# Hybrid layer: attention, state-space branch, gates, and a grouped mixture of experts

A Trainium2 kernel in Tile, and a series of changes to it. Each change is traced through the code, then its result is given.

The kernel mixes windowed attention and a state-space branch under sigmoid-like gates, then runs 16 experts on routed tokens. Most matmul operands are split into high and low parts and summed as three products in PSUM. The expert part walks 24 tiles of 128 slots: for each pair of experts, one tile per expert and one shared tile with 64 slots each. `gather` brings token rows from `h2d` into `xg`, `gather_out` brings the same rows of `out` into `og`, `down` adds the expert product, and `scatter` writes the rows back. Dependencies are tracked automatically, except that `access` removes edges on `out` between tiles that hold no two different experts of one group of four.

## The inputs

The reference program's inputs, by name, type and shape:

~~~text
x: float32 [1, 1024, 1024]
mix_norm_gain: float32 [1, 1024]
w_in: float32 [1, 1024, 4096]
b_gate: float32 [1, 2048]
q_gain: float32 [1, 64]
k_gain: float32 [1, 64]
rel_bias: float32 [1, 8, 320]
ssm_lambda_re: float32 [1, 32, 64]
ssm_lambda_im: float32 [1, 32, 64]
ssm_log_step: float32 [1, 32]
ssm_b_re: float32 [1, 32, 64, 16]
ssm_b_im: float32 [1, 32, 64, 16]
ssm_c_re: float32 [1, 32, 16, 64]
ssm_c_im: float32 [1, 32, 16, 64]
ssm_d: float32 [1, 512]
w_glu: float32 [1, 512, 512]
b_glu: float32 [1, 512]
w_branch: float32 [1, 1024, 1024]
w_out: float32 [1, 1024, 1024]
ffn_norm_gain: float32 [1, 1024]
w_group_router: float32 [1, 1024, 4]
group_bias: float32 [1, 4]
w_expert_router: float32 [1, 1024, 16]
expert_bias: float32 [1, 16]
w_e_gate: float32 [1, 16, 1024, 256]
w_e_up: float32 [1, 16, 1024, 256]
w_e_down: float32 [1, 16, 256, 1024]
~~~

## The kernel

This version passes the check below. Parts that the changes do not touch are left out, as marked.

~~~python
import math
from collections import deque
from contextlib import ExitStack
import concourse.bass as bass
import concourse.tile as tile
from concourse import mybir
from concourse._compat import with_exitstack
F32 = mybir.dt.float32
F32R = mybir.dt.float32r
BF = mybir.dt.bfloat16
I32 = mybir.dt.int32
U32 = mybir.dt.uint32
AF = mybir.ActivationFunctionType
OP = mybir.AluOpType
AX = mybir.AxisListType
T = 1024
D = 1024
KB = 8
EPS = 1e-6
BIG = 1e30
NS = 40
NX1 = 7
AH = 3
PRE = (0, 1, 2)
FB, FT, FQ, FP = 4, 1, 2, 1
PR = 1000
@with_exitstack
def hybrid_layer(ctx, tc, a, out, dbg=None):
    nc = tc.nc
    dbg = dbg or {}
    act, dve, pe, pool, sp = nc.scalar, nc.vector, nc.tensor, nc.gpsimd, nc.sync
    const = ctx.enter_context(tc.tile_pool(name="const", bufs=1))
    main = ctx.enter_context(tc.tile_pool(name="main", bufs=NS))
    dram = ctx.enter_context(tc.tile_pool(name="dram", bufs=1, space=bass.MemoryType.DRAM))
    pass
    def s4(shape, dt, name):
        return main.tile(shape, dt, name=name, tag="s4")
    def f(ap):
        return ap.bitcast(F32)
    def r(ap):
        return ap.bitcast(F32R)
    def dump(name, ap):
        if name in dbg:
            sp.dma_start(dbg[name], ap)
    bg = deque()
    NP = [0]
    def pump(n=1):
        if not bg:
            NP[0] += 1
        for _ in range(n):
            while bg:
                try:
                    next(bg[0])
                    break
                except StopIteration:
                    bg.popleft()
    ident = const.tile([128, 128], F32, name="ident")
    iot = const.tile([128, 128], F32, name="iot")
    pool.iota(iot, pattern=[[1, 128]], base=0, channel_multiplier=-1, allow_small_or_imprecise_dtypes=True)
    dve.tensor_scalar(ident, iot, 0.0, None, op0=OP.is_equal)
    nhalf = const.tile([128, 16], F32, name="nhalf")
    dve.memset(nhalf, -0.5)
    gmix = const.tile([128, KB], F32, name="gmix")
    hb = const.tile([128, 16], F32, name="hb")
    hg = const.tile([128, 4], F32, name="hg")
    qg = const.tile([128, 1], F32, name="qg")
    kg = const.tile([128, 1], F32, name="kg")
    small = const.tile([128, 16], F32, name="small")
    ss = const.tile([128, KB], F32, name="ss")
    rs = const.tile([128, KB], F32, name="rs")
    ph0, ph1 = ExitStack(), ExitStack()
    nrm = ph0.enter_context(tc.tile_pool(name="nrm", reuse_waits="tile", bufs=1))
    prm = ph1.enter_context(tc.tile_pool(name="prm", reuse_waits="tile", bufs=1))
    x1 = ph1.enter_context(tc.tile_pool(name="x1", reuse_waits="tile", bufs=NX1))
    ps = ph1.enter_context(tc.tile_pool(name="ps1", reuse_waits="tile", bufs=1, space=bass.MemoryType.PSUM))
    def pst(tag, bufs, n=512, p=128):
        t = ps.tile([128, 512], F32, name=tag, tag=tag, bufs=bufs)
        return t[:p, :n]
    def e4(shape, dt, name):
        return x1.tile(shape, dt, name=name, tag="e4")
    def unit_load(src, c0, name):
        lo = s4([128, KB, 128], F32, name + "r")
        sp.dma_start(lo, src[:, c0:c0 + 128].rearrange("(k p) c -> p k c", p=128))
        return lo
    def split(raw, name, new=None):
        hi = (new or s4)(list(raw.shape), F32R, name + "h")
        lo = (new or s4)(list(raw.shape), F32R, name + "l")
        act.activation(hi, raw, AF.Copy)
        dve.tensor_sub(lo, raw, f(hi))
        return hi, lo
# ... lines 91 to 103 left out
    def norm_x(b):
        junk = e4([128, D], F32, "junk")
        act.activation(junk, xt[b], AF.Square, accum_out=ss[:, b:b + 1])
        dve.tensor_scalar(small[:, b:b + 1], ss[:, b:b + 1], 1.0 / D, EPS, op0=OP.mult, op1=OP.add)
        pool.tensor_tensor(rs[:, b:b + 1], small[:, b:b + 1], nhalf[:, :1], op=OP.pow)
        dve.tensor_scalar(xt[b], xt[b], rs[:, b:b + 1], None, op0=OP.mult)
    def x_transpose(p, b, kb):
        pe.transpose(p[:, b % 4 * 128:b % 4 * 128 + 128], xt[b][:, kb * 128:(kb + 1) * 128], ident)
    def h_out(p, half, kb):
        c = slice(512 * half, 512 * half + 512)
        act.activation(hh[kb][:, c], p, AF.Copy, scale=gmix[:, kb:kb + 1])
        dve.scalar_tensor_tensor(hl[kb][:, c], p, gmix[:, kb:kb + 1], f(hh[kb])[:, c],
                                 op0=OP.mult, op1=OP.subtract)
# ... lines 117 to 125 left out
    with tc.manual_schedule():
# ... lines 127 to 140 left out
        def second(kb):
            p = pst(("tr", "inc")[kb // 2 % 2], 2)
            for b in range(4, 8):
                x_transpose(p, b, kb)
            h_out(p, 1, kb)
        u_unit(0, 2, second)
        uw[3] = split(uw_raw[3], "uw")
        P = {}
        for n, w in (("lstep", 16), ("lre", 16), ("lim", 16)):
            P[n] = prm.tile([128, w], F32, name=n)
# ... lines 151 to 153 left out
        for n in ("bre", "bim", "cre", "cim"):
            if n[0] == "c":
                P[n] = prm.tile([128, 16, 16], F32, name=n)
            sp.dma_start(P[n], a[n])
        tmask = prm.tile([128, 128], F32, name="tmask")
        sp.dma_start(tmask, a["tmask"])
        ztail = prm.tile([128, 128], F32, name="ztail")
        dve.memset(ztail, 0.0)
        dsk = prm.tile([32, 16, 16], F32, name="dsk")
# ... lines 163 to 167 left out
        def pt(name, w=16):
            return prm.tile([128, w], F32, name=name)
# ... lines 170 to 176 left out
        MAGIC = 12582912.0
# ... lines 178 to 184 left out
        PI = 3.1415925
# ... lines 186 to 190 left out
        pw = [prm.tile([128, 16, 9], F32, name=n) for n in ("pwr", "pwi")]
        tq = [pt(f"tq{i}", 64) for i in range(4)]
        def cmul(dst, x, y, w):
            t = [q[:, :16 * w].rearrange("p (n w) -> p n w", w=w) for q in tq]
            dve.tensor_mul(t[0], x[0], y[0])
            dve.tensor_mul(t[1], x[1], y[1])
            dve.tensor_mul(t[2], x[0], y[1])
            dve.tensor_mul(t[3], x[1], y[0])
            dve.tensor_sub(dst[0], t[0], t[1])
            dve.tensor_add(dst[1], t[2], t[3])
        def pc(k0, k1, bc=None):
            v = [q[:, :, k0:k1] for q in pw]
            return [q.to_broadcast([128, 16, bc]) for q in v] if bc else v
# ... lines 204 to 240 left out
        bb = [prm.tile([128, 16, 16], F32, name=n) for n in ("bbr", "bbi")]
# ... lines 242 to 252 left out
        ncim = prm.tile([128, 16, 16], F32, name="ncim")
        dve.tensor_scalar(ncim, P["cim"], -1.0, None, op0=OP.mult)
        dmask = prm.tile([32, 16], F32, name="dmask")
# ... lines 256 to 258 left out
        bbd = prm.tile([128, 2, 4, 32], F32, name="bbd")
# ... lines 260 to 263 left out
    ud = [dram.tile([128, 8, 128], F32, name=f"ud{m}") for m in range(4)]
    gd = [dram.tile([16384 + 128], F32, name=f"gd{m}") for m in range(4)]
    for m in range(4):
        sp.dma_start(gd[m][16384:].rearrange("(p c) -> p c", p=1), ztail[:1])
    yd = [dram.tile([128, 8, 128], F32, name=f"yd{m}") for m in range(4)]
    U, TB, Z = {}, {}, {}
    zd = [dram.tile([128, T], F32, name=f"zd{m}") for m in range(4)]
    ET, YT = {}, {}
    def ssm_e(q):
        sl = slice(4 * q, 4 * q + 4)
        E = s4([128, 2, 4, 128], F32, "E")
# ... lines 275 to 302 left out
    CAW, TW, US = {}, {}, {}
    def ssm_coef(q):
# ... lines 305 to 308 left out
        CA = e4([128, 2, 4, 8, 16], F32, "CA")
# ... lines 310 to 318 left out
        W = e4([128, 2, 4, 16, 8], F32, "W")
# ... lines 320 to 329 left out
    def ssm_wt(q):
        CA, W = CAW[q]
        WT = e4([128, 2, 512], F32, "WT")
# ... lines 333 to 343 left out
    def ssm_taps(q):
        sl = slice(4 * q, 4 * q + 4)
        CA, W = CAW[q]
# ... lines 347 to 357 left out
        G = e4([128, 4, 128], F32, "G")[:32]
# ... lines 359 to 361 left out
    def ssm_u(q):
        Uq = e4([128, 8, 128], F32, "U")
        sp.dma_start(Uq, bass.AP(tensor=ud[q].tensor, offset=ud[q].offset, ap=[[128, 128], [16384, 8], [1, 128]]))
        US[q] = Uq
    def ssm_tt(q):
        Tt = e4([128, 8, 128], F32, "Tt")
        sp.dma_start(Tt, bass.AP(tensor=gd[q].tensor, offset=gd[q].offset, ap=[[16, 128], [2048, 8], [1, 128]]))
        TB[q] = Tt
    def ssm_mask(q):
        pool.tensor_tensor(TB[q], TB[q], tmask[:, None, :].to_broadcast([128, 8, 128]), op=OP.mult)
# ... lines 372 to 387 left out
    def ssm():
# ... lines 389 to 404 left out
        for q in range(4):
# ... lines 406 to 433 left out
            S = e4([128, 2, 4, 128], F32, "S")
# ... lines 435 to 451 left out
            Y = e4([128, 8, 128], F32, "Y")
# ... lines 453 to 511 left out
    def split_next():
        if raws:
            s, t = raws.popleft()
            wts[s].append(split(t, "q"))
            more()
# ... lines 517 to 527 left out
    def norm_qk():
        dst, rn = scale.popleft()
        dst = dst.rearrange("p (h d) -> p h d", h=8)
        dve.tensor_mul(dst, dst, rn[:, :, None].to_broadcast([128, 8, 64]))
    stack, btab, built = {}, {}, set()
    def build_pair(p, half, tag="pt"):
        if half == 0:
            stack[p] = [s4([128, T], F32R, n) for n in ("qh", "ql", "kh", "kl")]
        for w, g in enumerate((qg, kg)):
            hi, lo = stack[p][2 * w:2 * w + 2]
            x = pst(tag, 2)
            for b in range(4):
                pe.transpose(x[:, 128 * b:128 * b + 128],
                             qk[p // 2][2 * half + b // 2][:, b % 2, 256 * w + 128 * (p % 2):256 * w + 128 * (p % 2) + 128],
                             ident)
            c = slice(512 * half, 512 * half + 512)
            act.activation(hi[:, c], x, AF.Copy, scale=g)
            dve.scalar_tensor_tensor(lo[:, c], x, g, f(hi)[:, c], op0=OP.mult, op1=OP.subtract)
            if w:
                built.add((p, half))
            yield
    first = build_pair(0, 0, "tr")
    for s in range(3):
        W = wts[s]
        if s:
            qk[s - 1] = [s4([128, 2, 512], F32, "qk") for _ in range(4)]
        for half in range(2):
# ... lines 555 to 582 left out
            st = nrm.tile([128, 2, 4, 8], F32, name="st", tag="st", bufs=2)
            for j in range(4):
                dst = qk[s - 1][2 * half + j // 2][:, j % 2]
                sq = nrm.tile([128, 512], F32, name="sq", tag="sq", bufs=2)
# ... lines 587 to 593 left out
    def norm_rest():
        yield
        while scale:
            norm_qk()
            yield
# ... lines 599 to 607 left out
    wk = ph2.enter_context(tc.tile_pool(name="wk", reuse_waits="tile", bufs=1))
    ps = ph2.enter_context(tc.tile_pool(name="ps2", reuse_waits="tile", bufs=1, space=bass.MemoryType.PSUM))
    yah, yal = [], []
    def load_bias(h):
        t = wk.tile([128, 640], F32, name="bias", tag="bias", bufs=4)
        sp.dma_start(t, a["bias"][h])
        btab[h] = t
    gtd = dram.tile([len(PRE), 128, T], F32, name="gtd")
    def gate_load(m):
        t = s4([128, KB, 128], F32, "gr")
        sp.dma_start(t, a["w_in"][:, 2048 + 128 * m:2176 + 128 * m].rearrange("(k p) c -> p k c", p=128))
        return t
    def gates():
        for j, m in enumerate(PRE):
# ... lines 622 to 630 left out
            for half in range(2):
# ... lines 632 to 639 left out
                gt = wk.tile([128, 512], F32, name="gt", tag="gt", bufs=2)
# ... lines 641 to 643 left out
    gate = gates()
    def fill(n):
        for _ in range(n):
            next(gate, None)
# ... lines 648 to 656 left out
    SM, PT, OV = {}, {}, {}
# ... lines 658 to 660 left out
    def do_qk(n):
        p, i = divmod(n, 8)
        nk = min(i + 1, 5)
        k0 = 128 * (i + 1 - nk)
        S = [ps.tile([128, 2, 512], F32, name=f"S{o}", tag=f"S{o}", bufs=1) for o in range(2)]
        nh, w = (2, 320) if nk == 5 else (1, 128 * nk)
        Qh, Ql, Kh, Kl = stack[p]
        for m, (qt, kt) in enumerate(((Qh, Kh), (Qh, Kl), (Ql, Kh))):
            for x in range(nh):
                for o in range(2):
                    r = slice(64 * o, 64 * o + 64)
                    pe.matmul(S[o][:, x, :w], qt[r, 128 * i:128 * i + 128], kt[r, k0 + w * x:k0 + w * x + w],
                              start=(m == 0), stop=(m == 2))
        SM[n] = (S, nh, w)
    def do_softmax(n):
        p, i = divmod(n, 8)
        S, nh, w = SM.pop(n)
        c0 = 640 - nh * w
        sm = wk.tile([128, 4], F32, name="sum", tag="sum", bufs=3)
        prs = []
        for o in range(2):
            sb = wk.tile([128, 640], F32, name="sb", tag="sb", bufs=5)
            mx = wk.tile([128, 1], F32, name="mx", tag="mx", bufs=4)
            dve.tensor_tensor_reduce(sb[:, :nh * w].rearrange("p (x w) -> p x w", x=nh), S[o][:, :nh, :w],
                                     btab[2 * p + o][:, c0:].rearrange("p (x w) -> p x w", x=nh),
                                     -1.0, BIG * 10, OP.add, OP.min, mx)
            act.activation(sb[:, :nh * w], sb[:, :nh * w], AF.Exp, bias=mx, scale=-1.0,
                           accum_out=sm[:, o:o + 1])
            prs.append(sb)
        for o in range(2):
            dve.reciprocal(sm[:, 2 + o:3 + o], sm[:, o:o + 1])
            dve.tensor_scalar(prs[o][:, :nh * w], prs[o][:, :nh * w], sm[:, 2 + o:3 + o], None, op0=OP.mult)
        PT[n] = prs
    def do_tr(n):
        i = n % 8
        nk = min(i + 1, 5)
        prs = PT.pop(n)
        pt = wk.tile([128, 1280], F32, name="pt", tag="pt", bufs=2)
        blocks = [(o, k) for o in range(2) for k in range(nk)]
        for c in range(0, 2 * nk, 4):
            part = blocks[c:c + 4]
            x = pst("pt", 2)
            for j, (o, k) in enumerate(part):
                pe.transpose(x[:, 128 * j:128 * j + 128], prs[o][:, 128 * k:128 * k + 128], ident)
            act.activation(pt[:, 128 * c:128 * (c + len(part))], x[:, :128 * len(part)], AF.Copy)
        PT[n] = pt
    def do_pv(n):
        p, i = divmod(n, 8)
        nk = min(i + 1, 5)
        pt = PT.pop(n)
        if i % 4 == 0:
            OV[0] = pst("o", 1)
        ov = OV[0]
        for j in range(nk):
            for o in range(2):
                r = slice(64 * o, 64 * o + 64)
                kb = i + 1 - nk + j
                pe.matmul(ov[r, 128 * (i % 4):128 * (i % 4) + 128],
                          vv[kb // 2][:, kb % 2, 128 * p + 64 * o:128 * p + 64 * o + 64],
                          pt[:, 128 * (nk * o + j):128 * (nk * o + j) + 128], start=(j == 0), stop=(j == nk - 1))
        if i == 0:
            yah[p] = s4([128, T], F32R, "yah")
            yal[p] = s4([128, T], F32R, "yal")
        if i % 4 == 3:
            c = slice(128 * i - 384, 128 * i + 128)
            act.activation(yah[p][:, c], ov, AF.Copy)
            dve.tensor_sub(yal[p][:, c], ov, f(yah[p])[:, c])
        if i == 7 and "yat" in dbg:
            sp.dma_start(dbg["yat"][128 * p:128 * p + 128], f(yah[p]))
            sp.dma_start(dbg["yal"][128 * p:128 * p + 128], f(yal[p]))
    for h in range(2):
        load_bias(h)
    NI = 32
    fill(FB)
    for n in range(-2, NI):
        if n >= 0 and n % 8 == (2 if n < 8 else 0) and n // 8 + 1 < 4:
            for half in range(2):
                bg.append(build_pair(n // 8 + 1, half))
            for h in range(2):
                load_bias(2 * (n // 8) + 2 + h)
        if n == 24:
            for q in range(4):
                Z[q] = s4([128, T], F32, "z")
                sp.dma_start(Z[q], zd[q])
        if n + 2 < NI:
            while ((n + 2) // 8, (n + 2) % 8 // 4) not in built:
                pump()
            do_qk(n + 2)
            fill(FQ if n < 0 else FP)
        if n == -1:
            for _ in build_pair(0, 1):
                pass
        if 0 <= n + 1 < NI:
            do_tr(n + 1)
            fill(FT)
        if n + 2 < NI:
            do_softmax(n + 2)
        if n >= 0:
            do_pv(n)
            fill(FT)
            pump(2 if n < 8 else 1)
        if n == NI - 3:
            fu0 = gate_load(units[0][1])
        if n == NI - 2:
            fu0 = split(fu0, "fu")
    for _ in gate:
        pass
    while bg:
        pump()
# ... lines 770 to 772 left out
    tp = ph3.enter_context(tc.tile_pool(name="tp", reuse_waits="tile", bufs=1))
    xp = ph3.enter_context(tc.tile_pool(name="xp", reuse_waits="tile", bufs=8))
    ps = ph3.enter_context(tc.tile_pool(name="ps3", reuse_waits="tile", bufs=1, space=bass.MemoryType.PSUM))
    def h512(name):
        return tp.tile([128, 512], F32, name=name, tag=name, bufs=2)
    def x4(shape, dt, name):
        return xp.tile(shape, dt, name=name, tag="x4")
    def half_unit_load(src, r0, c0):
        t = tp.tile([128, 4, 128], F32, name="hur", tag="hur", bufs=2)
        sp.dma_start(t, src[r0:r0 + 512, c0:c0 + 128].rearrange("(k p) c -> p k c", p=128))
        return t
    def half_unit_split(t):
        w = x4([128, 2, 4, 128], F32R, "hu")
        act.activation(w[:, 0], t, AF.Copy)
        dve.tensor_sub(w[:, 1], t, f(w)[:, 0])
        return w[:, 0], w[:, 1]
    def full_unit_load(c0):
        lo = x4([128, KB, 128], F32, "fur")
        sp.dma_start(lo, a["w_in"][:, c0:c0 + 128].rearrange("(k p) c -> p k c", p=128))
        return lo
    def full_unit_split(lo):
        return split(lo, "fu", x4)
    def proj(w, xh, xl, nk):
        p = [pst("mm", 8) for _ in range(2)]
        wh, wl = w
        for kb in range(nk):
            for n, (ww, hx) in enumerate(((wh, xh), (wh, xl), (wl, xh))):
                for half in range(2):
                    pe.matmul(p[half], ww[:, kb], hx[kb][:, 512 * half:512 * half + 512],
                              start=(kb == 0 and n == 0), stop=(kb == nk - 1 and n == 2))
        return p
    def u_load(u):
        if u[0] == "g":
            return full_unit_load(2048 + 128 * u[1])
        if u[0] == "b":
            return half_unit_load(a["w_branch"], 512 * u[1], 128 * u[2])
        return half_unit_load(a["w_glu"], 0, 128 * u[1])
    def u_split(u, t):
        return full_unit_split(t) if u[0] == "g" else half_unit_split(t)
    raw, spl = {1: u_load(units[1])}, {0: fu0}
    zh, zl = [], []
# ... lines 814 to 817 left out
    def out_load(n):
        for kb in range(len(wor), len(wor) + n):
            wor.append(x4([128, D], F32, "wor"))
            sp.dma_start(wor[kb], a["w_out"][128 * kb:128 * kb + 128])
    def out_split(n):
        for kb in range(len(woh), len(woh) + n):
            woh.append(s4([128, D], F32R, "woh"))
            wol.append(s4([128, D], F32R, "wol"))
            act.activation(woh[kb], wor[kb], AF.Copy)
            (pool if kb % 2 else dve).tensor_tensor(wol[kb], wor[kb], f(woh[kb]), op=OP.subtract)
    for n, u in enumerate(units):
# ... lines 829 to 867 left out
        else:
            m = u[2]
            tg = tgs.pop(8 * u[1] + m)
            if u[1] == 0:
                p = proj(w, yah, yal, 4)
                am[m] = s4([128, T], F32, "am")
                for half in range(2):
                    c = slice(512 * half, 512 * half + 512)
                    dve.scalar_tensor_tensor(am[m][:, c], tg[half], 1.0, p[half], op0=OP.add, op1=OP.mult)
            else:
                p = proj(w, ysh, ysl, 4)
                mh.append(s4([128, T], F32R, "mh"))
                ml.append(s4([128, T], F32R, "ml"))
                for half in range(2):
                    c = slice(512 * half, 512 * half + 512)
                    t = h512("t")
                    dve.scalar_tensor_tensor(t, tg[half], 1.0, p[half], op0=OP.add, op1=OP.mult)
                    (pool if m < 7 else dve).tensor_tensor(t, t, am[m][:, c], op=OP.add)
                    act.activation(mh[m][:, c], t, AF.Copy)
                    dve.tensor_sub(ml[m][:, c], t, f(mh[m])[:, c])
                am.pop(m)
# ... lines 889 to 892 left out
    RAW = {}
    def load_expert(e):
# ... lines 895 to 901 left out
        for k in range(2):
            t = s4([128, D], F32, "w2r")
            sp.dma_start(t, a["wed"][e, 128 * k:128 * k + 128])
            t2.append(t)
        return t1, t2
    out_split(2)
    ph3.close()
    ph4 = ExitStack()
    rt = ph4.enter_context(tc.tile_pool(name="rt", reuse_waits="tile", bufs=1))
    xp = ph4.enter_context(tc.tile_pool(name="xp4", reuse_waits="tile", bufs=7))
    ps = ph4.enter_context(tc.tile_pool(name="ps4", reuse_waits="tile", bufs=1, space=bass.MemoryType.PSUM))
    h2d = dram.tile([T, D], F32, name="h2d")
    def rtile(name, shape, dt=F32, bufs=1):
        return rt.tile(shape, dt, name=name, tag=name, bufs=bufs)
    grow = x4([128, D], F32, "grow")
    sp.dma_start(grow, bass.AP(tensor=a["gffn"].tensor, offset=a["gffn"].offset, ap=[[0, 128], [1, D]]))
    rbias = rtile("rbias", [128, 24])
    sp.dma_start(rbias, bass.AP(tensor=a["rbias"].tensor, offset=a["rbias"].offset, ap=[[0, 128], [1, 24]]))
    gT = rtile("gT", [128, KB])
    sp.dma_start(gT, a["gffnT"])
    wr = rtile("wr", [128, KB, 24])
    sp.dma_start(wr, a["w_router"])
    dve.tensor_mul(wr, wr, gT[:, :, None].to_broadcast([128, KB, 24]))
    i144 = rtile("i144", [128, 144])
    pool.iota(i144, pattern=[[1, 144]], base=0, channel_multiplier=0, allow_small_or_imprecise_dtypes=True)
    thr = rtile("thr", [128, 2, 2, 4])
    dve.memset(thr[:, :, 0], 191.5)
    dve.memset(thr[:, :, 1], 127.5)
    thr = thr.rearrange("p a b e -> p (a b e)")
    eoff = rtile("eoff", [128, 16])
    pool.iota(eoff, pattern=[[1152, 16]], base=0, channel_multiplier=0, allow_small_or_imprecise_dtypes=True)
    dve.tensor_add(thr, thr, eoff)
    tok1 = rtile("tok1", [128, 8])
    pool.iota(tok1, pattern=[[128, 8]], base=1, channel_multiplier=1, allow_small_or_imprecise_dtypes=True)
    tri = rtile("tri", [128, 128], BF)
    dve.tensor_scalar(tri, iot, 0.0, None, op0=OP.is_gt)
    ones = rtile("ones", [128, 128], BF)
    dve.memset(ones, 1.0)
    cum = rtile("cum", [128, 16], BF)
    dve.tensor_scalar(cum, eoff, 1.0 / 128, None, op0=OP.mult)
    slot = ps.tile([128, 288], F32, name="slot", tag="slot", bufs=1)
    sq2, rs2 = rtile("sq2", [128, 16]), rtile("rs2", [128, 8])
    X1, X1T, LG, CH = {}, {}, {}, {}
    def x1_transpose(b, hf):
        if hf == 0:
            X1T[b] = x4([128, KB, 128], F32, "x1T")
        p = pst("tr", 2)
        for i in range(4):
            kb = 4 * hf + i
            pe.transpose(p[:, 128 * i:128 * i + 128], X1[b][:, 128 * kb:128 * kb + 128], ident)
        act.activation(X1T[b][:, 4 * hf:4 * hf + 4].rearrange("p k c -> p (k c)"), p, AF.Copy)
    def logits(b, hf):
        if hf == 0:
            LG[b] = pst("lg", 2)
        for kb in range(4 * hf, 4 * hf + 4):
            pe.matmul(LG[b][:, :24], X1T[b][:, kb], wr[:, kb], start=(kb == 0), stop=(kb == 7))
    def choose(b):
        X1T.pop(b)
        lg = rtile("lg", [128, 24], bufs=2)
        w = rtile("w", [128, 64], bufs=2)
        ix = rtile("ix", [128, 16], U32, bufs=2)
        g8, e8 = w[:, 0:8], w[:, 8:16]
        gi, ei, pen = w[:, 16:17], w[:, 18:20], w[:, 20:24]
# ... lines 965 to 981 left out
        OH = rtile("OH", [128, 2, 16], bufs=2)
        dve.tensor_tensor(OH, i144[:, None, :16].to_broadcast([128, 2, 16]),
                          ei[:, :, None].to_broadcast([128, 2, 16]), op=OP.is_equal)
        mk = rtile("mk", [128, 16], BF, bufs=2)
        dve.tensor_add(mk, OH[:, 0], OH[:, 1])
        dve.tensor_scalar(w1, e2, 1.0, gs, op0=OP.add, op1=OP.mult)
        dve.reciprocal(wk2[:, 0:1], w1)
        dve.tensor_mul(wk2[:, 1:2], wk2[:, 0:1], e2)
        CH[b] = (OH, mk, wk2)
        return last
    def place(b):
        OH, mk, wk2 = CH.pop(b)
        r = LG.pop(b)[:, 32:48]
        pe.matmul(r, tri, mk, start=True, stop=False, skip_group_check=True)
        pe.matmul(r, ones, cum, start=False, stop=True, skip_group_check=True)
        rk = rtile("rk", [128, 32], bufs=2)
        up, rk = rk[:, :16], rk[:, 16:]
        dve.tensor_tensor(up, r, thr, op=OP.is_gt)
# ... lines 1000 to 1008 left out
        LR = []
        for kx in range(2):
            L = rtile("L", [128, 128], bufs=4)
            R = rtile("R", [128, 2, 144], bufs=4)
# ... lines 1013 to 1017 left out
    def slots(b):
        for kx, (L, R) in enumerate(CH.pop(b)):
            pe.matmul(slot, L, R.rearrange("p a c -> p (a c)"), start=(b == 0 and kx == 0),
                      stop=(b == 7 and kx == 1), skip_group_check=True)
    def norm(b):
        dve.tensor_scalar(small[:, b:b + 1], sq2[:, 2 * b:2 * b + 1], sq2[:, 2 * b + 1:2 * b + 2], 1.0 / D,
                          op0=OP.add, op1=OP.mult)
        dve.tensor_scalar(small[:, b:b + 1], small[:, b:b + 1], EPS, None, op0=OP.add)
        pool.tensor_tensor(rs2[:, b:b + 1], small[:, b:b + 1], nhalf[:, :1], op=OP.pow)
    def h2_store(b):
        h2 = x4([128, D], F32, "h2")
        act.activation(h2, X1[b], AF.Copy, scale=rs2[:, b:b + 1])
        pool.tensor_tensor(h2, h2, grow, op=OP.mult)
        sp.dma_start(h2d[128 * b:128 * b + 128], h2)
        X1.pop(b)
    for b in range(8):
        xr = X1[b] = x4([128, D], F32, "xr")
        sp.dma_start(xr, a["x"][128 * b:128 * b + 128])
        tsl = slice(128 * b, 128 * b + 128)
        for half in range(2):
            c = slice(512 * half, 512 * half + 512)
            p = pst("mm", 3)
            for kb in range(KB):
                pe.matmul(p, mh[kb][:, tsl], woh[kb][:, c], start=(kb == 0), stop=False)
                pe.matmul(p, mh[kb][:, tsl], wol[kb][:, c], start=False, stop=False)
                pe.matmul(p, ml[kb][:, tsl], woh[kb][:, c], start=False, stop=(kb == 7))
                if half == 0 and b:
                    if kb == 3:
# ... lines 1046 to 1072 left out
    h2_store(7)
    idx = const.tile([128, 144], I32, name="idx")
    gh = const.tile([128, 144], F32, name="gh")
    idr = const.tile([128, 8], I32, name="idr")
    ghr = const.tile([128, 8], F32, name="ghr")
    te = rtile("te", [128, 144])
    sl = rtile("sl", [128, 288])
    slr = rtile("slr", [128, 2, 2, 4])
    ter = rtile("ter", [128, 8])
    dve.tensor_scalar(te, slot[:, :144], 0.0, 4096.0, op0=OP.is_equal, op1=OP.mult)
    dve.scalar_tensor_tensor(idx, slot[:, :144], -1.0, te, op0=OP.add, op1=OP.add)
    dve.tensor_copy(sl, slot)
    dve.tensor_scalar(gh, sl[:, 144:], 0.5, None, op0=OP.mult)
    s6 = sl.rearrange("p (w g h e c) -> p w g h e c", w=2, g=2, h=2, e=4)
    for w in range(2):
        dve.tensor_add(slr[:, w], s6[:, w, :, 0, :, 1], s6[:, w, :, 1, :, 1])
    slf = slr.rearrange("p w g e -> p w (g e)")
    dve.tensor_scalar(ter, slf[:, 0], 0.0, 4096.0, op0=OP.is_equal, op1=OP.mult)
    dve.scalar_tensor_tensor(idr, slf[:, 0], -1.0, ter, op0=OP.add, op1=OP.add)
    last_dve = dve.tensor_scalar(ghr, slf[:, 1], 0.5, None, op0=OP.mult)
    cntp = pst("lg", 2)
    pe.matmul(cntp[:, :16], ones, cum, start=True, stop=True)
    cnt = const.tile([128, 17], F32, name="cnt")
    cnti = const.tile([128, 17], I32, name="cnti")
    dve.tensor_sub(cnt[:, :16], cntp[:, :16], eoff)
    dve.tensor_scalar(cnt[:, :16], cnt[:, :16], 1.0 / 128, 127.5 / 128, op0=OP.mult, op1=OP.add)
    dve.tensor_scalar(cnt[:, :16], cnt[:, :16], MAGIC, None, op0=OP.add)
# ... lines 1100 to 1109 left out
    sm = ph5.enter_context(tc.tile_pool(name="sm", reuse_waits="tile", bufs=1))
    ps = ph5.enter_context(tc.tile_pool(name="ps5", reuse_waits="tile", bufs=1, space=bass.MemoryType.PSUM))
    xg = [sm.tile([128, D], F32, name=f"xg{i}") for i in range(3)]
    og = [sm.tile([128, D], F32, name=f"og{i}") for i in range(3)]
    pairs = [(8 * g + e, 8 * g + e + 4) for e in range(4) for g in range(2)]
    WT = {}
    split_q = deque()
    def split_expert(e):
        WT[e] = ([], [])
        for i, t in enumerate(RAW[e][0]):
            WT[e][0].append(split(t, "w1"))
            yield
        for t in RAW[e][1]:
            WT[e][1].append(split(t, "w2"))
            yield
    tiles = []
    for a_, b_ in pairs:
        for e in (a_, b_):
            tiles.append(((e,), idx[:, 9 * e:9 * e + 1], gh[:, 9 * e:9 * e + 1]))
        i = 4 * (a_ // 8) + a_ % 4
        tiles.append(((a_, b_), idr[:, i:i + 1], ghr[:, i:i + 1]))
    XT, HID = {}, {}
    acc = []
    def gather(n):
        return pool.indirect_dma_start(out=xg[n % 3], out_offset=None, in_=h2d,
                                in_offset=bass.IndirectOffsetOnAxis(ap=tiles[n][1], axis=0),
                                bounds_check=T - 1, oob_is_err=False)
    def access(n, ins):
        for m, o in acc:
            if m != n and not any(x // 4 == y // 4 and x != y for x in tiles[m][0] for y in tiles[n][0]):
                tc.declare_no_dep(ins.ins, o.ins, reason="other rows of the output")
        acc.append((n, ins))
    def gather_out(n):
        access(n, pool.indirect_dma_start(
            out=og[n % 3], out_offset=None, in_=out,
            in_offset=bass.IndirectOffsetOnAxis(ap=tiles[n][1], axis=0),
            bounds_check=T - 1, oob_is_err=False))
    def scatter(n):
        access(n, pool.indirect_dma_start(
            out=out, out_offset=bass.IndirectOffsetOnAxis(ap=tiles[n][1], axis=0),
            in_=og[n % 3], in_offset=None, bounds_check=T - 1, oob_is_err=False))
    def xpose(n):
        both = len(tiles[n][0]) == 2
        hi = s4([128, KB, 128], F32 if both else F32R, "xT" if both else "xh")
        lo = None if both else s4([128, KB, 128], F32R, "xl")
        for hf in range(2):
            p = pst("tr", 2)
            for i in range(4):
                kb = 4 * hf + i
                pe.transpose(p[:, 128 * i:128 * i + 128], xg[n % 3][:, 128 * kb:128 * kb + 128], ident)
            c = hi[:, 4 * hf:4 * hf + 4].rearrange("p k c -> p (k c)")
            act.activation(c, p, AF.Copy)
            if lo is not None:
                dve.tensor_sub(lo[:, 4 * hf:4 * hf + 4].rearrange("p k c -> p (k c)"), p, f(c))
        XT[n] = (hi, lo)
    def gate_up(n, mid, step):
        es, _, gcol = tiles[n]
        hi, lo = XT.pop(n)
        p = pst("h", 2)
        for kb in range(KB):
            if lo is None:
                for i, e in enumerate(es):
                    c = slice(64 * i, 64 * i + 64)
                    pe.matmul(p[c], hi[:, kb, c], RAW[e][0][kb // 2][:, kb % 2], start=(kb == 0), stop=(kb == 7))
            else:
                wh, wl = [t[:, kb % 2] for t in WT[es[0]][0][kb // 2]]
                pe.matmul(p, hi[:, kb], wh, start=(kb == 0), stop=False)
                pe.matmul(p, hi[:, kb], wl, start=False, stop=False)
                pe.matmul(p, lo[:, kb], wh, start=False, stop=(kb == 7))
            if kb == 3:
                mid()
            if kb % 2:
                step()
        t = sm.tile([128, 512], F32, name="sil", tag="sil", bufs=2)
        act.activation(t[:, :256], p[:, :256], AF.Tanh, scale=0.5)
        dve.scalar_tensor_tensor(t[:, :256], t[:, :256], 1.0, p[:, :256], op0=OP.add, op1=OP.mult)
        dve.scalar_tensor_tensor(t[:, 256:], t[:, :256], gcol, p[:, 256:], op0=OP.mult, op1=OP.mult)
        HID[n] = t
    def hid_t(n):
        both = len(tiles[n][0]) == 2
        t = HID.pop(n)
        p = pst("ht", 1, n=256)
        for i in range(2):
            pe.transpose(p[:, 128 * i:128 * i + 128], t[:, 256 + 128 * i:384 + 128 * i], ident)
        hi = sm.tile([128, 256], F32 if both else F32R, name="hif" if both else "hih",
                     tag="hif" if both else "hih", bufs=1 if both else 2)
        lo = None
        act.activation(hi, p, AF.Copy)
        if not both:
            lo = sm.tile([128, 256], F32R, name="hil", tag="hil", bufs=2)
            dve.tensor_sub(lo, p, f(hi))
        HID[n] = (hi, lo)
    def down(n, step):
        es = tiles[n][0]
        hi, lo = HID.pop(n)
        for half in range(2):
            c = slice(512 * half, 512 * half + 512)
            p = pst("y", 2)
            for k in range(2):
                ks = slice(128 * k, 128 * k + 128)
                if lo is None:
                    for i, e in enumerate(es):
                        pe.matmul(p[64 * i:64 * i + 64], hi[:, 128 * k + 64 * i:128 * k + 64 * i + 64],
                                  RAW[e][1][k][:, c], start=(k == 0), stop=(k == 1))
                else:
                    wh, wl = WT[es[0]][1][k]
                    pe.matmul(p, hi[:, ks], wh[:, c], start=(k == 0), stop=False)
                    pe.matmul(p, hi[:, ks], wl[:, c], start=False, stop=False)
                    pe.matmul(p, lo[:, ks], wh[:, c], start=False, stop=(k == 1))
            dve.tensor_add(og[n % 3][:, c], p, og[n % 3][:, c])
            step()
        scatter(n)
    NT = len(tiles)
    seq = [e for p in pairs for e in p]
    for e in seq[:2]:
        if e not in RAW:
            RAW[e] = load_expert(e)
    for n in range(2):
        pool.memset(xg[n], 0.0)
        last = gather(n)
    with tc.issue_after(last.ins):
        for t in xg[2:] + og:
            pool.memset(t, 0.0)
    with tc.issue_after(last_act.ins), tc.issue_after(last_dve.ins):
        parts = split_expert(seq[0])
        for _ in range(4):
            next(parts)
        xpose(0)
        for _ in parts:
            pass
    for n in range(NT + 1):
        if n < NT:
            es = tiles[n][0]
            i = seq.index(es[0])
            if n % 3 == 0:
                bg.append(split_expert(seq[i + 1]))
            if n % 3 < 2 and i + 2 < 16:
                RAW[seq[i + 2]] = load_expert(seq[i + 2])
            if n % 3 == 2 and i + 2 < 16:
                bg.append(split_expert(seq[i + 2]))
            if n + 2 < NT:
                gather(n + 2)
            gather_out(n)
            if n + 1 < NT:
                xpose(n + 1)
            gate_up(n, (lambda: hid_t(n - 1)) if n else (lambda: None), pump)
        else:
            hid_t(n - 1)
        if n:
            down(n - 1, pump)
        while bg:
            pump()
    ph5.close()
    ph6 = ExitStack()
    sm = ph6.enter_context(tc.tile_pool(name="ov", reuse_waits="tile", bufs=1))
    ps = ph6.enter_context(tc.tile_pool(name="ps6", reuse_waits="tile", bufs=1, space=bass.MemoryType.PSUM))
    idd = dram.tile([128, 144], I32, name="idd")
    ghd = dram.tile([128, 144], F32, name="ghd")
# ... lines 1268 to 1270 left out
    with tc.If(most > 2):
        for e in range(16):
            mine = nc.values_load(cnti[0:1, e:e + 1], min_val=0, max_val=9)
            with tc.If(mine > 2):
                t1, t2 = load_expert(e)
                with tc.For_i(2, mine) as j:
                    xo = sm.tile([128, D], F32, name="xo")
                    yo = sm.tile([128, D], F32, name="yo")
                    io = sm.tile([128, 1], I32, name="io")
                    go = sm.tile([128, 1], F32, name="go")
                    sp.dma_start(io, idd[:, bass.ds(j + 9 * e, 1)])
                    sp.dma_start(go, ghd[:, bass.ds(j + 9 * e, 1)])
                    dve.memset(xo, 0.0)
                    dve.memset(yo, 0.0)
                    off = bass.IndirectOffsetOnAxis(ap=io[:, :1], axis=0)
                    pool.indirect_dma_start(out=xo, out_offset=None, in_=h2d, in_offset=off,
                                            bounds_check=T - 1, oob_is_err=False)
                    pool.indirect_dma_start(out=yo, out_offset=None, in_=out, in_offset=off,
                                            bounds_check=T - 1, oob_is_err=False)
                    xT = s4([128, KB, 128], F32, "xT")
                    for hf in range(2):
                        p = pst("tr", 2)
                        for i in range(4):
                            kb = 4 * hf + i
                            pe.transpose(p[:, 128 * i:128 * i + 128], xo[:, 128 * kb:128 * kb + 128], ident)
                        act.activation(xT[:, 4 * hf:4 * hf + 4].rearrange("p k c -> p (k c)"), p, AF.Copy)
                    p = pst("h", 1)
                    for kb in range(KB):
                        pe.matmul(p, xT[:, kb], t1[kb // 2][:, kb % 2], start=(kb == 0), stop=(kb == 7))
                    t = sm.tile([128, 512], F32, name="so")
# ... lines 1301 to 1306 left out
                    ht = sm.tile([128, 256], F32, name="ho")
                    act.activation(ht, p, AF.Copy)
                    for half in range(2):
                        c = slice(512 * half, 512 * half + 512)
# ... lines 1311 to 1313 left out
                        dve.tensor_add(yo[:, c], p, yo[:, c])
                    pool.indirect_dma_start(out=out, out_offset=off, in_=yo, in_offset=None,
                                            bounds_check=T - 1, oob_is_err=False)
    ph6.close()
def _layout(i):
    import numpy as np
    def g(n):
        return np.asarray(i[n])[0]
    def pair(v):
        return v.reshape(16, 2, 64, -1).transpose(1, 2, 0, 3).reshape(128, 16, -1)
    def swap(v):
        return v.reshape(4, 8, 16, -1).transpose(0, 2, 1, 3).reshape(512, -1)
    q, k = np.arange(128)[:, None], np.arange(640)[None, :]
    hidden = ((q < 64) & (k >= 576)) | ((q >= 64) & (k < 64))
    d = np.broadcast_to(g("ssm_d").reshape(16, 2, 1, 16), (16, 2, 16, 16))
    o = {
        "x": g("x"),
        "gmix": g("mix_norm_gain").reshape(8, 128).T,
        "w_in": g("w_in"),
        "bgate": g("b_gate").reshape(16, 128).T,
        "qg": np.tile(g("q_gain"), 2)[:, None],
        "kg": np.tile(g("k_gain"), 2)[:, None],
        "bias": np.where(hidden[None], np.float32(-BIG), g("rel_bias")[:, np.clip(512 + q - k, -63, 256) + 63]),
        "lstep": pair(np.repeat(g("ssm_log_step")[:, None], 64, 1))[:, :, 0],
        "lre": pair(g("ssm_lambda_re"))[:, :, 0],
        "lim": pair(g("ssm_lambda_im"))[:, :, 0],
        "bre": pair(g("ssm_b_re")),
        "bim": pair(g("ssm_b_im")),
        "cre": pair(g("ssm_c_re").transpose(0, 2, 1)),
        "cim": pair(g("ssm_c_im").transpose(0, 2, 1)),
        "dsk": d.transpose(1, 2, 0, 3).reshape(32, 16, 16),
        "tmask": ((16 * (np.arange(128) % 8))[:, None] + np.arange(128) < 128).astype(np.float32),
        "bglu": swap(g("b_glu")[:, None]).reshape(4, 128).T,
        "w_glu": swap(swap(g("w_glu")).T).T,
        "w_branch": np.concatenate([g("w_branch")[:512], swap(g("w_branch")[512:])]),
        "w_out": g("w_out"),
        "gffn": g("ffn_norm_gain"),
        "gffnT": g("ffn_norm_gain").reshape(8, 128).T,
        "w_router": np.concatenate([g("w_group_router"), np.zeros((D, 4), np.float32), g("w_expert_router")], 1
                                   ).reshape(8, 128, 24).transpose(1, 0, 2),
        "rbias": np.concatenate([g("group_bias"), np.full(4, -BIG, np.float32), g("expert_bias")]),
        "weg": g("w_e_gate"),
        "weu": g("w_e_up"),
        "wed": g("w_e_down"),
    }
    return {n: np.ascontiguousarray(v) for n, v in o.items()}
def kernel(**inputs):
    import concourse.bacc as _bacc
    import concourse.tile as _tile
    from concourse import mybir as _mybir
    from concourse.bass_utils import run_bass_kernel_spmd as _run
    nc = _bacc.Bacc("TRN2", target_bir_lowering=False, num_devices=1)
    arrays, a = {}, {}
    for name, v in _layout(inputs).items():
        arrays[f"in_{name}"] = v
        a[name] = nc.dram_tensor(f"in_{name}", v.shape, _mybir.dt.from_np(v.dtype), kind="ExternalInput").ap()
    out = nc.dram_tensor("out_y", (T, D), F32, kind="ExternalOutput").ap()
    with _tile.TileContext(nc, schedule_with_timeline_sim=True) as tc:
        hybrid_layer(tc, a, out)
    r = _run(nc, [arrays], core_ids=[0])
    return r.results[0]["out_y"].reshape(1, T, D)
~~~

## The check

Each version is built for the chip and then run in the instruction-level simulator with its race detector on. The run must end, and the outputs must be finite and agree with the reference within bounds. A version can fail by a data race (a PSUM bank conflict among them), a semaphore race, a deadlock, NaN or inf, wrong values, a read of memory that it has not written, or a refusal by the build. The simulator fills memory that was never written with NaN and refuses most reads of bytes that still belong to an earlier tile. Tile gives a tile its slot at its first write; tiles of one tag take their slots in the order in which the code first writes them, while other ready work may be reordered; a deadlock over slots is found when the kernel is built.

## Change 1, to the kernel above

~~~diff
--- before.py
+++ after.py
@@ -21,8 +21,10 @@
 NS = 40
 NX1 = 7
 AH = 3
-PRE = (0, 1, 2)
-FB, FT, FQ, FP = 4, 1, 2, 1
+PRE = (0, 1, 2, 4)
+FB, FQ = 4, 2
+LIGHT, HEAVY, TAIL = (1, 1, 1), (0, 0, 1), (2, 2, 2)
+SH = 2
 PR = 1000
 @with_exitstack
 def hybrid_layer(ctx, tc, a, out, dbg=None):
@@ -738,6 +740,7 @@
                 bg.append(build_pair(n // 8 + 1, half))
             for h in range(2):
                 load_bias(2 * (n // 8) + 2 + h)
+        steps = TAIL if n + 2 >= NI else LIGHT if (n + SH) % 8 < 4 else HEAVY
         if n == 24:
             for q in range(4):
                 Z[q] = s4([128, T], F32, "z")
@@ -746,18 +749,18 @@
             while ((n + 2) // 8, (n + 2) % 8 // 4) not in built:
                 pump()
             do_qk(n + 2)
-            fill(FQ if n < 0 else FP)
+            fill(FQ if n < 0 else steps[0])
         if n == -1:
             for _ in build_pair(0, 1):
                 pass
         if 0 <= n + 1 < NI:
             do_tr(n + 1)
-            fill(FT)
+            fill(steps[1])
         if n + 2 < NI:
             do_softmax(n + 2)
         if n >= 0:
             do_pv(n)
-            fill(FT)
+            fill(steps[2])
             pump(2 if n < 8 else 1)
         if n == NI - 3:
             fu0 = gate_load(units[0][1])
@@ -933,6 +936,16 @@
     dve.tensor_add(thr, thr, eoff)
     tok1 = rtile("tok1", [128, 8])
     pool.iota(tok1, pattern=[[128, 8]], base=1, channel_multiplier=1, allow_small_or_imprecise_dtypes=True)
+    trash = rtile("trash", [128, 144])
+    trash2 = rtile("trash2", [128, 8])
+    pool.iota(trash, pattern=[[128, 4], [0, 36]], base=T + 1, channel_multiplier=1,
+              allow_small_or_imprecise_dtypes=True)
+    pool.iota(trash2, pattern=[[128, 2], [0, 4]], base=T + 513, channel_multiplier=1,
+              allow_small_or_imprecise_dtypes=True)
+    nothing = x4([128, D], F32, "nothing")
+    pool.memset(nothing, 0.0)
+    for i in range(6):
+        sp.dma_start(out[T + 128 * i:T + 128 * i + 128], nothing)
     tri = rtile("tri", [128, 128], BF)
     dve.tensor_scalar(tri, iot, 0.0, None, op0=OP.is_gt)
     ones = rtile("ones", [128, 128], BF)
@@ -1079,7 +1092,7 @@
     sl = rtile("sl", [128, 288])
     slr = rtile("slr", [128, 2, 2, 4])
     ter = rtile("ter", [128, 8])
-    dve.tensor_scalar(te, slot[:, :144], 0.0, 4096.0, op0=OP.is_equal, op1=OP.mult)
+    dve.scalar_tensor_tensor(te, slot[:, :144], 0.0, trash, op0=OP.is_equal, op1=OP.mult)
     dve.scalar_tensor_tensor(idx, slot[:, :144], -1.0, te, op0=OP.add, op1=OP.add)
     dve.tensor_copy(sl, slot)
     dve.tensor_scalar(gh, sl[:, 144:], 0.5, None, op0=OP.mult)
@@ -1087,7 +1100,7 @@
     for w in range(2):
         dve.tensor_add(slr[:, w], s6[:, w, :, 0, :, 1], s6[:, w, :, 1, :, 1])
     slf = slr.rearrange("p w g e -> p w (g e)")
-    dve.tensor_scalar(ter, slf[:, 0], 0.0, 4096.0, op0=OP.is_equal, op1=OP.mult)
+    dve.scalar_tensor_tensor(ter, slf[:, 0], 0.0, trash2, op0=OP.is_equal, op1=OP.mult)
     dve.scalar_tensor_tensor(idr, slf[:, 0], -1.0, ter, op0=OP.add, op1=OP.add)
     last_dve = dve.tensor_scalar(ghr, slf[:, 1], 0.5, None, op0=OP.mult)
     cntp = pst("lg", 2)
@@ -1216,7 +1229,7 @@
                     pe.matmul(p, hi[:, ks], wh[:, c], start=(k == 0), stop=False)
                     pe.matmul(p, hi[:, ks], wl[:, c], start=False, stop=False)
                     pe.matmul(p, lo[:, ks], wh[:, c], start=False, stop=(k == 1))
-            dve.tensor_add(og[n % 3][:, c], p, og[n % 3][:, c])
+            act.activation(og[n % 3][:, c], p, AF.Copy)
             step()
         scatter(n)
     NT = len(tiles)
@@ -1228,8 +1241,7 @@
         pool.memset(xg[n], 0.0)
         last = gather(n)
     with tc.issue_after(last.ins):
-        for t in xg[2:] + og:
-            pool.memset(t, 0.0)
+        pool.memset(xg[2], 0.0)
     with tc.issue_after(last_act.ins), tc.issue_after(last_dve.ins):
         parts = split_expert(seq[0])
         for _ in range(4):
@@ -1249,7 +1261,6 @@
                 bg.append(split_expert(seq[i + 2]))
             if n + 2 < NT:
                 gather(n + 2)
-            gather_out(n)
             if n + 1 < NT:
                 xpose(n + 1)
             gate_up(n, (lambda: hid_t(n - 1)) if n else (lambda: None), pump)
@@ -1367,8 +1378,8 @@
     for name, v in _layout(inputs).items():
         arrays[f"in_{name}"] = v
         a[name] = nc.dram_tensor(f"in_{name}", v.shape, _mybir.dt.from_np(v.dtype), kind="ExternalInput").ap()
-    out = nc.dram_tensor("out_y", (T, D), F32, kind="ExternalOutput").ap()
+    out = nc.dram_tensor("out_y", (T + 768, D), F32, kind="ExternalOutput").ap()
     with _tile.TileContext(nc, schedule_with_timeline_sim=True) as tc:
         hybrid_layer(tc, a, out)
     r = _run(nc, [arrays], core_ids=[0])
-    return r.results[0]["out_y"].reshape(1, T, D)
+    return r.results[0]["out_y"][:T].reshape(1, T, D)
~~~

The change adds a fourth gate to `PRE`, reschedules `fill`, points empty slots at new zeroed rows of `out`, drops the `gather_out` calls, and fills `og` by an `act` copy. Two things are to be checked: whether each token row of `out` still ends as its earlier contents plus every expert's share after `scatter`, and whether `trash` and `trash2` give empty slots only indices outside the token rows.

In the kernel above `gather_out(n)` copies the tile's rows of `out` into `og[n % 3]`, `down` adds `p` to them, and `scatter` writes the sum back. Here `down` ends in `act.activation(og[n % 3][:, c], p, AF.Copy)`, so both 512-column halves hold the expert product alone. The printed `scatter` is unchanged: it names `in_=og[n % 3]` and no compute operation, so it is a plain store. Every token row it reaches is replaced. A token has two slots (`for kx in range(2)`), so where both lie in the 24 tiles the second store also erases the first share. Such a row ends as one expert's share, without its earlier contents.

An empty slot has 0 in `slot`, so its index is the trash value minus 1. From `trash` that is T + 128·a + p with a from 0 to 3, rows 1024 to 1535. From `trash2` it is rows 1536 to 1791. All lie above `bounds_check=T - 1` and are dropped, so the padding holds. `og` and `xg` are written before they are read, so the run ends, with wrong token rows.

Verdict: it gives wrong values.

Result: the version gave wrong values.

~~~text
output 0 (1, 1024, 1024): relative error 7.093e-01 (under 2e-2 is asked for); farthest at (0, 511, 470): 5.777670958195813e-05 for 149.361572265625
~~~

## Change 2, to the kernel above

~~~diff
--- before.py
+++ after.py
@@ -1367,8 +1367,8 @@
     for name, v in _layout(inputs).items():
         arrays[f"in_{name}"] = v
         a[name] = nc.dram_tensor(f"in_{name}", v.shape, _mybir.dt.from_np(v.dtype), kind="ExternalInput").ap()
-    out = nc.dram_tensor("out_y", (T, D), F32, kind="ExternalOutput").ap()
+    out = nc.dram_tensor("out_y", (T + 128, D), F32, kind="ExternalOutput").ap()
     with _tile.TileContext(nc, schedule_with_timeline_sim=True) as tc:
         hybrid_layer(tc, a, out)
     r = _run(nc, [arrays], core_ids=[0])
-    return r.results[0]["out_y"].reshape(1, T, D)
+    return r.results[0]["out_y"][:T].reshape(1, T, D)
~~~

The change declares `out` with 128 extra rows after the first `T` and returns only the first `T` rows. Two things are to be checked: whether every indirect DMA on `out` still reaches only token rows under `bounds_check=T - 1`, and whether nothing in the kernel or the returned slice depends on the contents of rows `T` and up.

`out_y` grows from 1024 to 1152 rows of 1024 values, and a row still starts at its index times D, so rows 0 to 1023 keep their places. The printed indirect DMAs on `out` are `gather_out`, `scatter` and the two in the `tc.For_i(2, mine)` loop. Each carries `bounds_check=T - 1`, which is 1023, with `oob_is_err=False`. `tok1` holds 1 to 1024 and the index subtracts 1, which gives 0 to 1023. An empty slot has `te` at 4096 and index 4095, above 1023, so it is skipped. The limit names T and not the height of the tensor, so no index from 1024 to 1151 is admitted either.

No printed line writes the rows from T up. A skipped partition of `gather_out` leaves `og` as it was: the zeros of `pool.memset(t, 0.0)` or data from an earlier tile, never padding. `gather` reads `h2d`, a separate tensor of T rows. `["out_y"][:T]` then keeps 1024 × 1024 values, exactly what `reshape(1, T, D)` needs, and leaves the padding out.

Verdict: it passes the check.

Result: the version passed the check.

## Change 3, on top of change 2

~~~diff
--- before.py
+++ after.py
@@ -21,8 +21,10 @@
 NS = 40
 NX1 = 7
 AH = 3
-PRE = (0, 1, 2)
-FB, FT, FQ, FP = 4, 1, 2, 1
+PRE = (0, 1, 2, 4)
+FB, FQ = 4, 2
+LIGHT, HEAVY, TAIL = (1, 1, 1), (0, 0, 1), (2, 2, 2)
+SH = 2
 PR = 1000
 @with_exitstack
 def hybrid_layer(ctx, tc, a, out, dbg=None):
@@ -738,6 +740,7 @@
                 bg.append(build_pair(n // 8 + 1, half))
             for h in range(2):
                 load_bias(2 * (n // 8) + 2 + h)
+        steps = TAIL if n + 2 >= NI else LIGHT if (n + SH) % 8 < 4 else HEAVY
         if n == 24:
             for q in range(4):
                 Z[q] = s4([128, T], F32, "z")
@@ -746,18 +749,18 @@
             while ((n + 2) // 8, (n + 2) % 8 // 4) not in built:
                 pump()
             do_qk(n + 2)
-            fill(FQ if n < 0 else FP)
+            fill(FQ if n < 0 else steps[0])
         if n == -1:
             for _ in build_pair(0, 1):
                 pass
         if 0 <= n + 1 < NI:
             do_tr(n + 1)
-            fill(FT)
+            fill(steps[1])
         if n + 2 < NI:
             do_softmax(n + 2)
         if n >= 0:
             do_pv(n)
-            fill(FT)
+            fill(steps[2])
             pump(2 if n < 8 else 1)
         if n == NI - 3:
             fu0 = gate_load(units[0][1])
@@ -933,6 +936,16 @@
     dve.tensor_add(thr, thr, eoff)
     tok1 = rtile("tok1", [128, 8])
     pool.iota(tok1, pattern=[[128, 8]], base=1, channel_multiplier=1, allow_small_or_imprecise_dtypes=True)
+    trash = rtile("trash", [128, 144])
+    trash2 = rtile("trash2", [128, 8])
+    pool.iota(trash, pattern=[[128, 4], [0, 36]], base=T + 1, channel_multiplier=1,
+              allow_small_or_imprecise_dtypes=True)
+    pool.iota(trash2, pattern=[[128, 2], [0, 4]], base=T + 513, channel_multiplier=1,
+              allow_small_or_imprecise_dtypes=True)
+    nothing = x4([128, D], F32, "nothing")
+    pool.memset(nothing, 0.0)
+    for i in range(6):
+        sp.dma_start(out[T + 128 * i:T + 128 * i + 128], nothing)
     tri = rtile("tri", [128, 128], BF)
     dve.tensor_scalar(tri, iot, 0.0, None, op0=OP.is_gt)
     ones = rtile("ones", [128, 128], BF)
@@ -1079,7 +1092,7 @@
     sl = rtile("sl", [128, 288])
     slr = rtile("slr", [128, 2, 2, 4])
     ter = rtile("ter", [128, 8])
-    dve.tensor_scalar(te, slot[:, :144], 0.0, 4096.0, op0=OP.is_equal, op1=OP.mult)
+    dve.scalar_tensor_tensor(te, slot[:, :144], 0.0, trash, op0=OP.is_equal, op1=OP.mult)
     dve.scalar_tensor_tensor(idx, slot[:, :144], -1.0, te, op0=OP.add, op1=OP.add)
     dve.tensor_copy(sl, slot)
     dve.tensor_scalar(gh, sl[:, 144:], 0.5, None, op0=OP.mult)
@@ -1087,7 +1100,7 @@
     for w in range(2):
         dve.tensor_add(slr[:, w], s6[:, w, :, 0, :, 1], s6[:, w, :, 1, :, 1])
     slf = slr.rearrange("p w g e -> p w (g e)")
-    dve.tensor_scalar(ter, slf[:, 0], 0.0, 4096.0, op0=OP.is_equal, op1=OP.mult)
+    dve.scalar_tensor_tensor(ter, slf[:, 0], 0.0, trash2, op0=OP.is_equal, op1=OP.mult)
     dve.scalar_tensor_tensor(idr, slf[:, 0], -1.0, ter, op0=OP.add, op1=OP.add)
     last_dve = dve.tensor_scalar(ghr, slf[:, 1], 0.5, None, op0=OP.mult)
     cntp = pst("lg", 2)
@@ -1139,15 +1152,10 @@
             if m != n and not any(x // 4 == y // 4 and x != y for x in tiles[m][0] for y in tiles[n][0]):
                 tc.declare_no_dep(ins.ins, o.ins, reason="other rows of the output")
         acc.append((n, ins))
-    def gather_out(n):
-        access(n, pool.indirect_dma_start(
-            out=og[n % 3], out_offset=None, in_=out,
-            in_offset=bass.IndirectOffsetOnAxis(ap=tiles[n][1], axis=0),
-            bounds_check=T - 1, oob_is_err=False))
     def scatter(n):
         access(n, pool.indirect_dma_start(
             out=out, out_offset=bass.IndirectOffsetOnAxis(ap=tiles[n][1], axis=0),
-            in_=og[n % 3], in_offset=None, bounds_check=T - 1, oob_is_err=False))
+            in_=og[n % 3], in_offset=None, compute_op=OP.add, bounds_check=T + 767, oob_is_err=True))
     def xpose(n):
         both = len(tiles[n][0]) == 2
         hi = s4([128, KB, 128], F32 if both else F32R, "xT" if both else "xh")
@@ -1228,8 +1236,7 @@
         pool.memset(xg[n], 0.0)
         last = gather(n)
     with tc.issue_after(last.ins):
-        for t in xg[2:] + og:
-            pool.memset(t, 0.0)
+        pool.memset(xg[2], 0.0)
     with tc.issue_after(last_act.ins), tc.issue_after(last_dve.ins):
         parts = split_expert(seq[0])
         for _ in range(4):
@@ -1249,7 +1256,6 @@
                 bg.append(split_expert(seq[i + 2]))
             if n + 2 < NT:
                 gather(n + 2)
-            gather_out(n)
             if n + 1 < NT:
                 xpose(n + 1)
             gate_up(n, (lambda: hid_t(n - 1)) if n else (lambda: None), pump)
@@ -1367,7 +1373,7 @@
     for name, v in _layout(inputs).items():
         arrays[f"in_{name}"] = v
         a[name] = nc.dram_tensor(f"in_{name}", v.shape, _mybir.dt.from_np(v.dtype), kind="ExternalInput").ap()
-    out = nc.dram_tensor("out_y", (T + 128, D), F32, kind="ExternalOutput").ap()
+    out = nc.dram_tensor("out_y", (T + 768, D), F32, kind="ExternalOutput").ap()
     with _tile.TileContext(nc, schedule_with_timeline_sim=True) as tc:
         hybrid_layer(tc, a, out)
     r = _run(nc, [arrays], core_ids=[0])
~~~

The change reworks the gate schedule, gives empty slots zeroed rows in six blocks past `T`, removes `gather_out` and the `og` memsets, and makes `scatter` accumulate. Two things are to be checked: whether scatters freed by `declare_no_dep` share no row of `out`, padding rows included, and whether `og[n % 3]` holds defined, correct contents when `tensor_add` in `down` reads it.

`access` frees tiles that hold no two different experts of one group of four; the diff leaves that test for token rows alone. For padding, tile `(e,)` reads column 9·e of `idx`, whose block is 9·e // 36 = e // 4, so its rows are T + 128·(e // 4) + p. Freed single tiles have different experts' groups and so different blocks. They end at row 1535, and `trash2` starts the shared tiles at 1536, one block per `a_ // 8`. Shared tiles inside one such block hold different experts of one group and keep their edge. `T + 767` admits the last row, so freed scatters share no padding.

`og` is made by `sm.tile`, which writes nothing. Its earlier writers, the memset over `xg[2:] + og` and `gather_out`, are both gone. `dve.tensor_add(og[n % 3][:, c], p, og[n % 3][:, c])` still takes it as an input. The loop at n = 1 calls `down(0, pump)`, whose half 0 reads `og[0]` before any line has written it, and the check refuses that read. From n = 3 the add would also carry in the share of tile n − 3, but that read comes later.

Verdict: it reads memory that it has not written, or goes out of bounds.

Result: the version read memory that it had not written, or went out of bounds.

~~~text
RuntimeError: Attempt to read data for sbuf tensor og0_7011 (id: 821) accessed memory that's potentially conflicting with
  - grow_5828 (line 782, id: 666)
  - sl_6977 (line 918, id: 813)
  - slr_6978 (line 918, id: 814)
  - ter_6979 (line 918, id: 815)
~~~

## Change 4, on top of change 2

~~~diff
--- before.py
+++ after.py
@@ -21,8 +21,10 @@
 NS = 40
 NX1 = 7
 AH = 3
-PRE = (0, 1, 2)
-FB, FT, FQ, FP = 4, 1, 2, 1
+PRE = (0, 1, 2, 4)
+FB, FQ = 4, 2
+LIGHT, HEAVY, TAIL = (1, 1, 1), (0, 0, 1), (2, 2, 2)
+SH = 2
 PR = 1000
 @with_exitstack
 def hybrid_layer(ctx, tc, a, out, dbg=None):
@@ -738,6 +740,7 @@
                 bg.append(build_pair(n // 8 + 1, half))
             for h in range(2):
                 load_bias(2 * (n // 8) + 2 + h)
+        steps = TAIL if n + 2 >= NI else LIGHT if (n + SH) % 8 < 4 else HEAVY
         if n == 24:
             for q in range(4):
                 Z[q] = s4([128, T], F32, "z")
@@ -746,18 +749,18 @@
             while ((n + 2) // 8, (n + 2) % 8 // 4) not in built:
                 pump()
             do_qk(n + 2)
-            fill(FQ if n < 0 else FP)
+            fill(FQ if n < 0 else steps[0])
         if n == -1:
             for _ in build_pair(0, 1):
                 pass
         if 0 <= n + 1 < NI:
             do_tr(n + 1)
-            fill(FT)
+            fill(steps[1])
         if n + 2 < NI:
             do_softmax(n + 2)
         if n >= 0:
             do_pv(n)
-            fill(FT)
+            fill(steps[2])
             pump(2 if n < 8 else 1)
         if n == NI - 3:
             fu0 = gate_load(units[0][1])
@@ -933,6 +936,11 @@
     dve.tensor_add(thr, thr, eoff)
     tok1 = rtile("tok1", [128, 8])
     pool.iota(tok1, pattern=[[128, 8]], base=1, channel_multiplier=1, allow_small_or_imprecise_dtypes=True)
+    trash = rtile("trash", [128, 1])
+    pool.iota(trash, pattern=[[0, 1]], base=T + 1, channel_multiplier=1, allow_small_or_imprecise_dtypes=True)
+    nothing = x4([128, D], F32, "nothing")
+    pool.memset(nothing, 0.0)
+    sp.dma_start(out[T:], nothing)
     tri = rtile("tri", [128, 128], BF)
     dve.tensor_scalar(tri, iot, 0.0, None, op0=OP.is_gt)
     ones = rtile("ones", [128, 128], BF)
@@ -1079,7 +1087,7 @@
     sl = rtile("sl", [128, 288])
     slr = rtile("slr", [128, 2, 2, 4])
     ter = rtile("ter", [128, 8])
-    dve.tensor_scalar(te, slot[:, :144], 0.0, 4096.0, op0=OP.is_equal, op1=OP.mult)
+    dve.tensor_scalar(te, slot[:, :144], 0.0, trash, op0=OP.is_equal, op1=OP.mult)
     dve.scalar_tensor_tensor(idx, slot[:, :144], -1.0, te, op0=OP.add, op1=OP.add)
     dve.tensor_copy(sl, slot)
     dve.tensor_scalar(gh, sl[:, 144:], 0.5, None, op0=OP.mult)
@@ -1087,7 +1095,7 @@
     for w in range(2):
         dve.tensor_add(slr[:, w], s6[:, w, :, 0, :, 1], s6[:, w, :, 1, :, 1])
     slf = slr.rearrange("p w g e -> p w (g e)")
-    dve.tensor_scalar(ter, slf[:, 0], 0.0, 4096.0, op0=OP.is_equal, op1=OP.mult)
+    dve.tensor_scalar(ter, slf[:, 0], 0.0, trash, op0=OP.is_equal, op1=OP.mult)
     dve.scalar_tensor_tensor(idr, slf[:, 0], -1.0, ter, op0=OP.add, op1=OP.add)
     last_dve = dve.tensor_scalar(ghr, slf[:, 1], 0.5, None, op0=OP.mult)
     cntp = pst("lg", 2)
@@ -1139,15 +1147,10 @@
             if m != n and not any(x // 4 == y // 4 and x != y for x in tiles[m][0] for y in tiles[n][0]):
                 tc.declare_no_dep(ins.ins, o.ins, reason="other rows of the output")
         acc.append((n, ins))
-    def gather_out(n):
-        access(n, pool.indirect_dma_start(
-            out=og[n % 3], out_offset=None, in_=out,
-            in_offset=bass.IndirectOffsetOnAxis(ap=tiles[n][1], axis=0),
-            bounds_check=T - 1, oob_is_err=False))
     def scatter(n):
         access(n, pool.indirect_dma_start(
             out=out, out_offset=bass.IndirectOffsetOnAxis(ap=tiles[n][1], axis=0),
-            in_=og[n % 3], in_offset=None, bounds_check=T - 1, oob_is_err=False))
+            in_=og[n % 3], in_offset=None, compute_op=OP.add, bounds_check=T + 127, oob_is_err=True))
     def xpose(n):
         both = len(tiles[n][0]) == 2
         hi = s4([128, KB, 128], F32 if both else F32R, "xT" if both else "xh")
@@ -1216,7 +1219,7 @@
                     pe.matmul(p, hi[:, ks], wh[:, c], start=(k == 0), stop=False)
                     pe.matmul(p, hi[:, ks], wl[:, c], start=False, stop=False)
                     pe.matmul(p, lo[:, ks], wh[:, c], start=False, stop=(k == 1))
-            dve.tensor_add(og[n % 3][:, c], p, og[n % 3][:, c])
+            act.activation(og[n % 3][:, c], p, AF.Copy)
             step()
         scatter(n)
     NT = len(tiles)
@@ -1228,8 +1231,7 @@
         pool.memset(xg[n], 0.0)
         last = gather(n)
     with tc.issue_after(last.ins):
-        for t in xg[2:] + og:
-            pool.memset(t, 0.0)
+        pool.memset(xg[2], 0.0)
     with tc.issue_after(last_act.ins), tc.issue_after(last_dve.ins):
         parts = split_expert(seq[0])
         for _ in range(4):
@@ -1249,7 +1251,6 @@
                 bg.append(split_expert(seq[i + 2]))
             if n + 2 < NT:
                 gather(n + 2)
-            gather_out(n)
             if n + 1 < NT:
                 xpose(n + 1)
             gate_up(n, (lambda: hid_t(n - 1)) if n else (lambda: None), pump)
~~~

The change reworks the gate schedule, points empty slots at 128 zeroed rows past `T`, removes `gather_out`, fills `og` by an `act` copy, and makes `scatter` accumulate. Two things are to be checked: whether `down` writes all of `og[n % 3]` before `scatter` reads it, and whether any two scatters that `declare_no_dep` leaves unordered touch disjoint rows of `out`, padding rows included.

`down` writes `og[n % 3]` by two copies of 512 columns, which together make D, and `p` covers 128 partitions, in a shared tile as two halves of 64. `scatter(n)` reads the buffer after both copies, so all of it is defined.

Pairs run (0, 4), (8, 12), (1, 5) and so on, so `declare_no_dep` frees any two tiles one or two apart. The three `og` buffers order only tiles three or more apart. `trash` is T + 1 + p in every column, so an empty slot on partition p means row T + p in every tile, and `T + 127` admits it. The 24 tiles hold 3,072 slots for at most 2,048 assignments, so at least 1,024 empty slots fall on 128 rows. Without a clash a row can take eight, already the average, and scores do not route evenly. Two freed scatters thus accumulate into one row. The Trainium skill, "DMA: Bandwidth & Descriptors", says nothing holds the bytes between an accumulate's read and write, and one queue does not order DMAs. `[:T]` drops those rows, so a chip's result is unharmed, but the check forbids the race.

Verdict: it fails with a data race.

Result: the version failed with a data race.

~~~text
RaceCondition: Single-core race (core 0)
READ(out_y) without proper synchronization with prior op WRITE(out_y) that updates DMASW0_49 to 48, but this READ only waited on DMASW0_49 >= 32. Both are SDMA packets (numbered per (queue, engine) ring, over the whole run, in the order their producers registered them): prior is packet #16 on SWDGE queue 0 (qPoolDynamic) engine 15; current is packet #20 on SWDGE queue 0 (qPoolDynamic) engine 15: same ring (engine 15), but no packet from #16 up to (not including) #20 carries DMB, and a bit on the later packet itself orders nothing before it. Remedy: DMB on the earlier packet (or one between the [cut]
[cut]
~~~
